# A change to a kernel

A Trainium2 kernel in Tile for eight cores. Each change is traced through the code before it is run; then its result is given, and at the end why.

## The inputs

From the reference program:

~~~python
D_MODEL = 1024
BATCH = 1
SEQ = 256
DEPTH = 2
CHUNK = 64
Q_BLOCK = 128
A_HEADS = 8
A_HEAD_DIM = 64
IDX_HEADS = 4
IDX_DIM = 64
TOPK_MAX = 256
B_HEADS = 4
B_HEAD_DIM = 64
C_HEADS = 8
C_HEAD_DIM = 64
REL_BUCKETS = 32
REL_MAX_DIST = 128
D_FF = 2816
N_EXPERTS = 8
TOP_K_EXPERTS = 2
D_FF_EXPERT = 3584
EPS = 1e-6
SUBLN_EPS = 1e-5
A_WIDTH = A_HEADS * A_HEAD_DIM
B_WIDTH = B_HEADS * 2 * B_HEAD_DIM
C_WIDTH = C_HEADS * C_HEAD_DIM
BRANCH_WIDTHS = (A_WIDTH, B_WIDTH, C_WIDTH)
MIX_WIDTH = A_WIDTH + B_WIDTH + C_WIDTH
N_BRANCHES = 3
IN_SIZES = (A_WIDTH, A_WIDTH, A_WIDTH,
            IDX_HEADS * IDX_DIM, IDX_DIM, IDX_HEADS,
            B_WIDTH, B_WIDTH, B_WIDTH,
            C_WIDTH, C_WIDTH, C_WIDTH,
            N_BRANCHES * D_MODEL)
IN_WIDTH = sum(IN_SIZES)
N_DENSE = (DEPTH + 1) // 2
N_MOE = DEPTH // 2
kernel_name = "hybrid_dsa_diff_stickbreak_moe_block"
_drawn_inputs = setup_float32
def setup_float32(seed: int = 0) -> dict:
    key = jax.random.key(0)
    ks = jax.random.split(key, 24)
    nrm = jax.random.normal
    f32 = jnp.float32
    w_br = jnp.concatenate(
        [nrm(ks[7 + j], (DEPTH, w, D_MODEL), f32) * w ** -0.5 for j, w in enumerate(BRANCH_WIDTHS)],
        axis=1)
    return {
        "x": nrm(ks[0], (BATCH, SEQ, D_MODEL), f32),
        "c": nrm(ks[1], (BATCH, D_MODEL), f32),
        "w_ada": nrm(ks[2], (DEPTH, D_MODEL, 6 * D_MODEL), f32) * 0.5 * D_MODEL ** -0.5,
        "b_ada": nrm(ks[3], (DEPTH, 6 * D_MODEL), f32) * 0.02,
        "norm1_g": 1.0 + 0.02 * nrm(ks[4], (DEPTH, D_MODEL), f32),
        "norm2_g": 1.0 + 0.02 * nrm(ks[5], (DEPTH, D_MODEL), f32),
        "w_in": nrm(ks[6], (DEPTH, D_MODEL, IN_WIDTH), f32) * D_MODEL ** -0.5,
        "w_br": w_br,
        "w_out": nrm(ks[10], (DEPTH, D_MODEL, D_MODEL), f32) * D_MODEL ** -0.5,
        "rel_bias": nrm(ks[11], (REL_BUCKETS, A_HEADS + B_HEADS), f32) * 0.5,
        "lam_params": nrm(ks[12], (DEPTH, 4, B_HEAD_DIM), f32) * 0.1,
        "subln_g": 1.0 + 0.02 * nrm(ks[13], (DEPTH, 2 * B_HEAD_DIM), f32),
        "ffn_w1": nrm(ks[14], (N_DENSE, D_MODEL, D_FF), f32) * D_MODEL ** -0.5,
        "ffn_w3": nrm(ks[15], (N_DENSE, D_MODEL, D_FF), f32) * D_MODEL ** -0.5,
        "ffn_w2": nrm(ks[16], (N_DENSE, D_FF, D_MODEL), f32) * D_FF ** -0.5,
        "router_w": nrm(ks[17], (N_MOE, D_MODEL, N_EXPERTS), f32) * D_MODEL ** -0.5,
        "router_b": nrm(ks[18], (N_MOE, N_EXPERTS), f32) * 0.01,
        "moe_w1": nrm(ks[19], (N_MOE, N_EXPERTS, D_MODEL, D_FF_EXPERT), f32) * D_MODEL ** -0.5,
        "moe_w3": nrm(ks[20], (N_MOE, N_EXPERTS, D_MODEL, D_FF_EXPERT), f32) * D_MODEL ** -0.5,
        "moe_w2": nrm(ks[21], (N_MOE, N_EXPERTS, D_FF_EXPERT, D_MODEL), f32) * D_FF_EXPERT ** -0.5,
        "final_g": 1.0 + 0.02 * nrm(ks[22], (D_MODEL,), f32),
    }
def setup_float32(seed=0):
    import zlib
    import numpy as np
    out = dict(_drawn_inputs(seed))
    spreads = {}
    factors = {'norm1_g': 4.492,
     'norm2_g': 2.927,
     'lam_params': 3.734,
     'subln_g': 7.828,
     'router_b': 23.502,
     'final_g': 7.994}
    for name, (base, spread) in spreads.items():
        noise = np.random.default_rng([zlib.crc32(name.encode()), seed]).standard_normal(out[name].shape)
        drawn = base * np.exp(spread * noise) if base else spread * noise
        out[name] = __import__('jax').numpy.asarray(drawn.astype(out[name].dtype))
    for name, factor in factors.items():
        out[name] = (out[name] * factor).astype(out[name].dtype)
    return out
def setup_inputs():
    return {k: jnp.asarray(v).astype(jnp.bfloat16) for k, v in setup_float32(0).items()}
~~~

## The kernel

This version passes the check below. Parts that the changes do not touch are left out, as marked.

~~~python
import math
import numpy as np
import ml_dtypes
import concourse.bass as bass
from concourse import mybir
from concourse.kernels.custom_comms.mesh import (
    tile_mesh_allgather_device,
    tile_mesh_alltoall_device,
)
DBG = None
ALL = [list(range(8))]
AX = ("core_a", "core_b", "hbm")
BF = mybir.dt.bfloat16
F16 = mybir.dt.float16
F32 = mybir.dt.float32
ACT = mybir.ActivationFunctionType
OP = mybir.AluOpType
X = mybir.AxisListType.X
NEG = -1.0e30
TAKEN = -3.0e38
AHEAD = 3
BL0 = 1280 + 512
CAP = 104
BUCKETS = [(15, -256, -91), (14, -90, -64), (13, -63, -46), (12, -45, -32), (11, -31, -23), (10, -22, -16),
# ... lines 25 to 28 left out
QI, KI, WI, KA = (0, 0), (0, 256), (0, 320), (0, 324)
QCB, KCB, V0 = (2, 0), (2, 128), (2, 256)
def input_shard_spec():
    return {
        "ffn_w1": (None, None, AX),
        "ffn_w3": (None, None, AX),
        "ffn_w2": (None, AX, None),
        "moe_w1": (None, AX, None, None),
        "moe_w3": (None, AX, None, None),
        "moe_w2": (None, AX, None, None),
        "x": (None, AX, None),
    }
def _consts():
# ... lines 42 to 64 left out
    f32 = np.concatenate([ident, tri, rep, h1, np.tile(key + 1.0, (128, 1))], 1).astype(np.float32)
# ... lines 66 to 73 left out
def kernel(tc, ins, outs):
    nc = tc.nc
    out = outs[0]
    V, S, T, G = nc.vector, nc.scalar, nc.tensor, nc.gpsimd
# ... lines 78 to 83 left out
    def dump(name, ap, core_shape=None):
        if DBG is None:
            return
        t = nc.dram_tensor("dbg_" + name, list(ap.shape), ap.dtype)
        nc.scalar.dma_start(out=t[:], in_=ap)
        DBG[name] = "dbg_" + name
    import contextlib
    with contextlib.ExitStack() as es:
        one = es.enter_context(tc.sbuf_pool(name="one", bufs=1))
        mw = es.enter_context(tc.sbuf_pool(name="mw", bufs=14))
        wk = es.enter_context(tc.sbuf_pool(name="wk", bufs=1))
        ps = es.enter_context(tc.psum_pool(name="ps", bufs=3))
        pt = es.enter_context(tc.psum_pool(name="pt", bufs=5))
        dr = es.enter_context(tc.tile_pool(name="dr", bufs=1, space=bass.MemoryType.DRAM))
        def psum(name):
            return ps.tile([128, 512], F32, tag="ps", name=name)
        def psa(name):
            return pt.tile([128, 512], F32, tag="pt", name=name)
        blob = one.tile([128, 2568], BF, name="blob")
        pack, bmask, cf = blob[:, 0:768], blob[:, 768:1280], blob[:, 1280:2568].bitcast(F32)
        vec = one.tile([42, 128], BF, name="vec")
        brow = one.tile([96, 128], BF, name="brow")
        crow = one.tile([8, 128], BF, name="crow")
        xrow = one.tile([32, 1024], BF, name="xrow")
        lim = one.tile([128, 258], F32, name="lim")
        onehot = one.tile([32, 512], BF, name="onehot")
        relb = one.tile([32, 12], BF, name="relb")
        nc.scalar.dma_start(out=crow[:], in_=ins["c"][0].rearrange("(k m) -> k m", m=128))
        nc.sync.dma_start(out=blob[:, 0:128], in_=cst["blob"][:, 0:128])
        warm = one.tile([128, 1], F32, name="warm")
# ... lines 114 to 117 left out
        G.dma_start(out=vec[0:16], in_=ins["norm1_g"].rearrange("l (k m) -> (l k) m", m=128))
        G.dma_start(out=vec[16:32], in_=ins["norm2_g"].rearrange("l (k m) -> (l k) m", m=128))
        G.dma_start(out=vec[32:40], in_=ins["final_g"].rearrange("(k m) -> k m", m=128))
        G.dma_start(out=vec[40:42], in_=ins["subln_g"][:, :])
        G.dma_start(out=relb[:], in_=ins["rel_bias"][:, :])
        G.dma_start(out=onehot[:], in_=cst["onehot"][:, :])
        def logexp():
            tc.keep_in_program_order(S.preload_act_table_set("natural_log_exp_and_others"))
        ada, win, wx = [None, None], [None, None], [None, None]
        def slot(name, a, b):
            return mw.tile([128, a, b], BF, tag="mw", name=name)
        bulk, more = [], [0]
        SYNC = mybir.DependencyInfo(mybir.DependencyClass.Sync, mybir.DependencyReason.DATA)
        def load(dst, src):
            d = nc.sync.dma_start(out=dst, in_=src)
            ahead = 6 if len(bulk) < 9 else AHEAD + more[0]
            if len(bulk) >= ahead:
                tc.add_manual_dep(d.ins, bulk[-ahead].ins.name, SYNC, reason="bulk loads leave the rings to the exchanges")
            bulk.append(d)
        def load_k(dst, src, parts=1):
            n = 8 // parts
            for q in range(parts):
                load(dst[:, q * n:q * n + n, :], src[:, q * n:q * n + n, :])
        def load_ada(l, part):
            src = ins["w_ada"][l].rearrange("(k p) n -> p k n", p=128)
            if part == 0:
                ada[l] = (slot(f"ada{l}_0", 8, 256), slot(f"ada{l}_1", 8, 512))
                load_k(ada[l][0], src[:, :, bass.ds(pid * 256, 256)], 2)
            else:
                load_k(ada[l][1], src[:, :, bass.ds(pid * 512 + 2048, 512)], 4)
        def load_in(l, between=None):
            src = ins["w_in"][l].rearrange("(k p) n -> p k n", p=128)
            w = win[l] = [slot(f"win{l}_{i}", 8, 512) for i in range(3)] + [slot(f"win{l}_3", 8, 384)]
            qa = ((1, 0, 0, 512, None),)
            for ti, dst, off, n, idx in ((0, 0, 1536, 324, None), (0, 324, 512, 128, head)) + qa * l + (
                                         (2, 128, 3908, 64, pid), (2, 192, 2372, 64, pid), (2, 0, 3396, 64, pid), (2, 64, 1860, 64, pid),
                                         (2, 256, 1024, 64, pid), (2, 320, 4420, 64, pid), (2, 384, 2884, 128, head)) + qa * (1 - l) + (
                                         (3, 0, 4932, 384, pid),):
                if (ti, dst) == (2, 256) and between is not None:
                    between()
                s = src[:, :, off:off + n] if idx is None else src[:, :, bass.ds(idx * n + off, n)]
                load_k(w[ti][:, :, dst:dst + n], s, 4 if n > 128 else n // 64)
        def load_br(l):
            t = [slot(f"wb{l}_{j}", 4, 1024) for j in range(3)]
            o = [slot(f"wo{l}_{j}", 4, 1024) for j in range(2)]
            wx[l] = (t, o)
            for dst, src in zip((t[2], t[1], t[0], o[0], o[1]), (ins["w_br"][l, 1024:], ins["w_br"][l, 512:1024], ins["w_br"][l, 0:512],
                                                                 ins["w_out"][l, 0:512], ins["w_out"][l, 512:])):
                for q in range(4):
                    load(dst[:, q, :], src[128 * q:128 * q + 128, :])
        load_ada(0, 0)
        load(blob[:, BL0:BL0 + 264], cst["blob"][:, BL0:BL0 + 264])
        nc.sync.dma_start(out=lim[:], in_=cst["lim"][bass.ds(pid, 1), :].to_broadcast([128, 258]))
        load_in(0, lambda: load(blob[:, 384:BL0], cst["blob"][:, 384:BL0]))
        load(blob[:, 128:384], cst["blob"][:, 128:384])
        load(blob[:, BL0 + 264:2568], cst["blob"][:, BL0 + 264:2568])
        load_ada(0, 1)
        wr = one.tile([128, 8, 8], BF, name="wr")
        load(wr[:], ins["router_w"][0].rearrange("(k p) e -> p k e", p=128))
        br = one.tile([32, 8], BF, name="br")
        load(br[:], ins["router_b"][:, :].to_broadcast([32, 8]))
        lamp = one.tile([128, 2, 256], BF, name="lamp")
        load(lamp[:], ins["lam_params"].rearrange("l a d -> (l a d)").unsqueeze(0).to_broadcast([128, 512]))
        more[0] = 1
        load_br(0)
        more[0] = 0
        fw1 = slot("fw1", 8, 352)
        fw3 = slot("fw3", 8, 352)
        fw2 = slot("fw2", 3, 1024)
        load_k(fw1, ins["ffn_w1"][0].rearrange("(k p) n -> p k n", p=128), 4)
        load_k(fw3, ins["ffn_w3"][0].rearrange("(k p) n -> p k n", p=128), 4)
        for b in range(2):
            load(fw2[:, b, :], ins["ffn_w2"][0, 128 * b:128 * b + 128])
        load(fw2[0:96, 2, :], ins["ffn_w2"][0, 256:352])
        load_ada(1, 0)
        load_ada(1, 1)
        load_in(1)
        load_br(1)
        moe_src = {n: ins[n][0, 0] for n in ("moe_w1", "moe_w3", "moe_w2")}
        def load_moe(n, i):
            t = slot(f"{n}_{i}", 8, 512)
            src = moe_src[n][:, i * 512:(i + 1) * 512].rearrange("(k p) n -> p k n", p=128)
            for q in range(4):
                load(t[:, 2 * q:2 * q + 2, :], src[:, 2 * q:2 * q + 2, :])
            return t
# ... lines 203 to 208 left out
        def w2_block(f, n):
            j = n // 2 * 28 + f
            return moe2[j // 16][:, j % 16, n % 2 * 128:n % 2 * 128 + 128]
# ... lines 212 to 215 left out
        monest = one.tile([128, 128], F32, name="mones")
        G.memset(monest[:], -1.0)
        mones = monest[:]
        eps6 = one.tile([128, 1], F32, name="eps6")
        G.memset(eps6[:], 1e-6)
        eps5 = one.tile([128, 1], F32, name="eps5")
        G.memset(eps5[:], 1e-5)
        cps = ps.tile([128, 8], BF, tag="ps", name="cpsum")
        T.transpose(cps[:], crow[:], ident[0:8, 0:8])
        sc_c = one.tile([128, 8, 2], BF, name="sc_c")
        csil = one.tile([128, 8], F32, name="csil")
        S.activation(csil[:], cps[:], ACT.Silu)
        logexp()
        V.tensor_copy(sc_c[:, :, 0], csil[:])
        V.tensor_tensor(sc_c[:, :, 1], csil[:], sc_c[:, :, 0], OP.subtract)
        vps = ps.tile([128, 96], BF, tag="ps", name="vps")
        T.transpose(vps[:], brow[:], ident[0:96, 0:96])
        bada = one.tile([128, 96], F32, name="bada")
        V.tensor_copy(bada[:], vps[:])
        def ada_mm(l, part):
            p = psum("ada")
            n = 2 + 2 * part
            mine = one.tile([128, n], F32, name=f"mine{l}{part}")
            for f in range(n):
                for k in range(8):
                    T.matmul(p[:, 2 * f:2 * f + 2], lhsT=ada[l][part][:, k, f * 128:f * 128 + 128], rhs=sc_c[:, k, :], start=k == 0, stop=k == 7)
            pv = p[:, 0:2 * n].rearrange("p (j t) -> p j t", t=2)
            V.tensor_tensor(mine[:], pv[:, :, 0], bada[:, bass.ds(vpid * n + (48 * l + 16 * part), n)], OP.add)
            V.tensor_tensor(mine[:], pv[:, :, 1], mine[:], OP.add)
            return mine
        modt = [[one.tile([128, 8, 2 + 2 * q], F32, name=f"mod{l}{q}") for q in range(2)] for l in range(2)]
        mod = {}
        for l in range(2):
            for j in range(6):
                mod[6 * l + j] = modt[l][j // 2 and 1][:].rearrange("p r f -> p (r f)")[:, 8 * (j if j < 2 else j - 2):8 * (j if j < 2 else j - 2) + 8]
        xt = one.tile([128, 8, 32], F32, name="xt")
        xps = ps.tile([128, 8, 32], BF, tag="ps", name="xps")
        for k in range(8):
            T.transpose(xps[:, k, :], xrow[:, k * 128:(k + 1) * 128], ident[0:32, 0:32])
        V.tensor_copy(xt[:], xps[:])
        vps = ps.tile([128, 42], BF, tag="ps", name="vps")
        T.transpose(vps[:], vec[:], ident[0:42, 0:42])
        vt = one.tile([128, 42], F32, name="vt")
        V.tensor_copy(vt[:], vps[:])
        n1g = [vt[:, 0:8], vt[:, 8:16]]
        n2g = [vt[:, 16:24], vt[:, 24:32]]
        fg = vt[:, 32:40]
        sub = [vt[:, 40:41], vt[:, 41:42]]
        nlam = []
        qbd = one.tile([128, 4, 128], F32, name="qbd")
        G.memset(qbd[:], 0.0)
        def bc(ap8):
            return ap8.unsqueeze(2).to_broadcast([128, 8, 32])
        HALVES = ((0, 4), (4, 8))
        THIRDS = ((0, 3), (3, 6), (6, 8))
        def rms(parts=HALVES):
            sq = wk.tile([128, 8, 32], F32, tag="y0", name="sq")
            sqs = wk.tile([128, 3, 32], F32, name="sqs")
            sp = psum("sp")
            for i, (n0, n1) in enumerate(parts):
                hf = slice(n0, n1)
                V.tensor_tensor(sq[:, hf, :], xt[:, hf, :], xt[:, hf, :], OP.mult)
                V.tensor_reduce(sqs[:, i, :], sq[:, hf, :].rearrange("p k t -> p t k"), axis=X, op=OP.add)
                T.matmul(sp[:, 0:32], lhsT=mones, rhs=sqs[:, i, :], start=i == 0, stop=i == len(parts) - 1)
            r = wk.tile([128, 32], F32, name="rstd")
            S.activation(r[:], sp[:, 0:32], ACT.Ln, scale=-1.0 / 1024, bias=eps6[:])
            S.activation(r[:], r[:], ACT.Exp, scale=-0.5)
            return r[:].unsqueeze(1).to_broadcast([128, 8, 32])
        @contextlib.contextmanager
        def exchange(*tiles):
            with tc.collective(replica_groups=ALL, shared_outs=[t[:] for t in tiles], sems=len(tiles)) as cc:
                sems = iter(cc.sems)
                def send(tile_, src, pattern=None, dst=None):
                    sem = next(sems)
                    kw = {"repeat": pattern} if pattern else {"rearrange": "R P S F -> S P R F"}
                    inc = cc.remote_dma_broadcast_einops(tile_[:] if dst is None else dst, src, remote_sem=sem, **kw)
                    cc.wait_inc(sem, inc, acquire=[tile_[:]])
                yield send
        def pair(parts, x):
            V.tensor_copy(parts[0], x)
            if len(parts) == 2:
                V.tensor_tensor(parts[1], x, parts[0], OP.subtract)
        def norm_mod(gain, scl, shf, npr=2, parts=HALVES):
            a = wk.tile([128, 8], F32, name="again")
            V.scalar_tensor_tensor(a[:], scl, 1.0, gain, OP.add, OP.mult)
            r = rms(parts)
            h = wk.tile([128, 8, 32], F32, name="hown")
            V.tensor_tensor(h[:], xt[:], bc(a[:]), OP.mult)
            hb = [wk.tile([128, 8, 32], F16, name=f"hb{i}") for i in range(max(npr, 1))]
            def half(i):
                hf = slice(4 * i, 4 * i + 4)
                b = shf[:, hf].unsqueeze(2).to_broadcast([128, 4, 32])
                V.tensor_tensor(h[:, hf, :], h[:, hf, :], r[:, hf, :], OP.mult)
                V.tensor_tensor(hb[0][:, hf, :], h[:, hf, :], b, OP.add)
                return hf, b
            if npr == 0:
                V.tensor_tensor(h[:], h[:], r, OP.mult)
                V.tensor_tensor(h[:], h[:], bc(shf), OP.add)
                for i in range(2):
                    S.copy(hb[0][:, 4 * i:4 * i + 4, :], h[:, 4 * i:4 * i + 4, :])
                return h, hb, None
            hg = [wk.tile([128, 4, 256], F16, name=f"hg0{i}") for i in range(2)] + [wk.tile([128, 8, 256], F16, name="hg1")]
            pat = "R p k t -> S p k R t"
            with exchange(*hg) as send:
                for i in range(2):
                    hf, b = half(i)
                    send(hg[i], hb[0][:, hf, :], pat, hg[i][:].rearrange("p k (r t) -> p k r t", r=8))
                V.tensor_tensor(h[:], h[:], bc(shf), OP.add)
                V.tensor_tensor(hb[1][:], h[:], hb[0][:], OP.subtract)
                send(hg[2], hb[1][:], pat, hg[2][:].rearrange("p k (r t) -> p k r t", r=8))
            return h, hb, lambda pr, k: hg[2][:, k, :] if pr else hg[k // 4][:, k % 4, :]
        def acc(out_, lhs, rhs, seq):
            for i, x in enumerate(seq):
                T.matmul(out_, lhsT=lhs(*x), rhs=rhs(*x), start=i == 0, stop=i == len(seq) - 1)
        def mixer(l):
            w = win[l]
            h, hb, hg = norm_mod(n1g[l], mod[6 * l + 1], mod[6 * l], parts=THIRDS if l else HALVES)
            dump(f"h{l}", h[:])
            KP = [(pr, k) for pr in range(2) for k in range(8)]
            NO = 2 if l == 0 else 1
            def proj(p, c, n, seq=KP):
                acc(p, lambda pr, k: w[c[0]][:, k, c[1]:c[1] + n], lambda pr, k: hg(pr, k), seq)
            p = psum("qi")
            for i in range(4):
                acc(p[0:64, i * 32:(i + 1) * 32], lambda pr, k: w[0][:, k, 64 * i:64 * i + 64], lambda pr, k: hb[pr][:, k, :], KP)
            acc(p[0:32, 128:132], lambda pr, k: hb[pr][:, k, :], lambda pr, k: w[0][:, k, 320:324], KP)
            qi = wk.tile([64, 128], F32, name="qi")
            V.tensor_copy(qi[:], p[0:64, 0:128])
            wit = wk.tile([32, 4], F32, name="wit")
            V.tensor_copy(wit[:], p[0:32, 128:132])
            T.matmul(p[:, 132:136], lhsT=rep[0:32, :], rhs=wit[:], start=True, stop=True)
            wi4 = wk.tile([128, 4], F32, name="wi4")
            wi = wk.tile([128, 1], F32, name="wi")
            V.tensor_tensor(wi4[:], p[:, 132:136], h1hot, OP.mult)
            V.tensor_reduce(wi[:], wi4[:], axis=X, op=OP.add)
            def queries_a():
                p = psum("qa")
                for j in range(4):
                    acc(p[:, j * 32:(j + 1) * 32], lambda pr, k: w[1][:, k, 128 * j:128 * j + 128], lambda pr, k: hb[pr][:, k, :], KP)
                for j in range(2):
                    for i in range(2):
                        S.activation(qbd[64 * i:64 * i + 64, j:j + 3:2, (2 * j + i) * 32:(2 * j + i) * 32 + 32],
                                     p[64 * i:64 * i + 64, 0:128].rearrange("p (j t) -> p j t", t=32)[:, j:j + 3:2, :], ACT.Copy, scale=0.125)
            if l == 1:
                queries_a()
            kag = wk.tile([128, 8, 128], F32, tag="x0", name="kag")
            vag = wk.tile([128, 2, 8, 64], F32, tag="x1", name="vag")
            crv = wk.tile([128, 8, 32], F32, name="crv")
            brv = wk.tile([128, 8, 32], F32, name="brv")
            grv = wk.tile([128, 8, 3, 32], F32, tag="x3", name="grv")
            gates = grv[:].rearrange("p r f t -> p (r f) t")
            with exchange(kag, vag, grv, crv, brv, *(modt[0][1:] if l == 0 else ())) as send:
                pk = psum("ki")
                proj(pk[0:64, 0:256], KI, 64)
                ki = wk.tile([64, 256], F32, name="ki")
                V.tensor_copy(ki[:], pk[0:64, 0:256])
                pa = psum("ka")
                acc(pa[:, 0:128], lambda pr, k: w[0][:, k, 324:452], lambda pr, k: hg(pr, k)[:, bass.ds(thalf * 128, 128)], KP)
                kas = wk.tile([128, 128], F32, name="kas")
                S.copy(kas[:], pa[:, 0:128])
                send(kag, kas[:], "R p f -> S p R f")
                pd = psum("dots")
                T.matmul(pd[:, 0:256], lhsT=qi[:], rhs=ki[:], start=True, stop=True)
                rw = wk.tile([128, 256], F32, tag="y0", name="rw")
                V.tensor_scalar(rw[:], pd[:, 0:256], 0.0, wi[:], OP.max, OP.mult)
                p = psum("score")
                T.matmul(p[:, 0:256], lhsT=rep, rhs=rw[:], start=True, stop=True)
                sc = wk.tile([128, 256], F32, tag="y1", name="sc")
                V.tensor_tensor(sc[:], p[:, 0:256], lim[:, 0:256], OP.add)
                m8 = wk.tile([128, 8], F32, name="m8")
                for _ in range(8):
                    V.max(m8[:], sc[:])
                    V.match_replace(sc[:], m8[:], sc[:], TAKEN)
                mk = wk.tile([128, 256], BF, name="mk")
                V.tensor_scalar(mk[:], sc[:], TAKEN, NEG, OP.not_equal, OP.mult)
                kcb = wk.tile([128, 256], F32, name="kcb")
                qcb = wk.tile([128, 256], F32, name="qcb")
                p = psum("kcb")
                proj(p[:, 0:256], KCB, 128)
                S.copy(kcb[:], p[:, 0:256])
                p = psum("qcb")
                proj(p[:, 0:256], QCB, 128)
                S.activation(qcb[:], p[:, 0:256], ACT.Copy, scale=0.125)
                if l == 0:
                    queries_a()
                z = psa("z")
                T.matmul(z[:, 0:256], lhsT=kcb[0:64, 0:128], rhs=qcb[0:64, 0:256], start=True, stop=False)
                T.matmul(z[:, 0:256], lhsT=ident, rhs=cm0, start=False, stop=True)
                T.matmul(z[:, 256:384], lhsT=kcb[0:64, 128:256], rhs=qcb[0:64, 128:256], start=True, stop=False)
                T.matmul(z[:, 256:384], lhsT=ident, rhs=cm1, start=False, stop=True)
                sp = wk.tile([128, 384], F32, tag="x7", name="sp")
                S.activation(sp[:], z[:, 0:384], ACT.Abs)
                zs = wk.tile([128, 384], F32, name="zs")
                S.copy(zs[:], z[:, 0:384])
                S.activation(sp[:], sp[:], ACT.Exp, scale=-1.0)
                S.activation(sp[:], sp[:], ACT.Ln, bias=1.0)
                V.scalar_tensor_tensor(sp[:], zs[:], 0.0, sp[:], OP.max, OP.add)
                sb = psa("sb")
                BLK = ((1, 0, 256), (0, 256, 128))
                for a, c, n in BLK:
                    T.matmul(sb[:, c:c + n], lhsT=qcb[64:128, a * 128:(a + 1) * 128], rhs=kcb[64:128, 0:n], start=True, stop=False)
                    T.matmul(sb[:, c:c + n], lhsT=anti, rhs=bmask[:, a * 256:a * 256 + n], start=False, stop=False)
                    T.matmul(sb[:, c:c + n], lhsT=anti, rhs=biasB[:, a, 0:n], start=False, stop=True)
                nmB = wk.tile([128, 2], F32, name="nmB")
                smB = wk.tile([128, 2], F32, name="smB")
                eB = wk.tile([128, 384], F32, name="eB")
                for i, (a, c, n) in enumerate(BLK):
                    V.tensor_reduce(nmB[:, i:i + 1], sb[:, c:c + n], axis=X, op=OP.max, negate=True)
                pv = psum("v")
                def proj_v(a):
                    acc(pv[:, a * 256:(a + 1) * 256], lambda pr, k: hg(pr, k)[:, a * 128:(a + 1) * 128], lambda pr, k: w[2][:, k, 256:512], KP)
                proj_v(0)
                proj_v(1)
                pv3 = pv[:, :].rearrange("p (a n) -> p a n", a=2)
                vas = wk.tile([128, 2, 64], F32, name="vas")
                S.copy(vas[:], pv3[:, :, 0:64])
                send(vag, vas[:], "R p b d -> S p b R d")
                vc = wk.tile([128, 2, 2, 64], F32, name="vc")
                vb = wk.tile([128, 2, 128], F32, name="vb")
# ... lines 435 to 437 left out
                if l == 0:
                    send(modt[0][1], ada_mm(0, 1)[:], "R p f -> S p R f")
                    for i in range(2):
                        pr = wk.tile([128, 2, 64], F32, name="lpr")
                        tc.keep_in_program_order(V.tensor_tensor(pr[:], lamp[:, i, :].rearrange("p (a b d) -> p a b d", a=2, b=2)[:, :, 0, :],
                                        lamp[:, i, :].rearrange("p (a b d) -> p a b d", a=2, b=2)[:, :, 1, :], OP.mult))
                        sm = wk.tile([128, 2], F32, name="lsm")
                        V.tensor_reduce(sm[:], pr[:], axis=X, op=OP.add)
                        S.activation(sm[:], sm[:], ACT.Exp)
                        t = one.tile([128, 1], F32, name=f"nlam{i}")
# ... lines 448 to 451 left out
                GP = KP[0:8 * NO]
                gt = wk.tile([128, 8, 3, 32], F32, tag="x2", name="gt")
                def gate(j):
                    p = psum("gate")
                    proj(p[:, 0:256], (3, 128 * j), 128, GP)
                    S.activation(gt[:, :, j, :], p[:, 0:256].rearrange("p (s t) -> p s t", t=32), ACT.Exp, scale=-1.0)
                gate(0)
                sa = psa("sa")
                for g in range(2):
                    for j in range(2):
                        T.matmul(sa[:, g * 256:(g + 1) * 256], lhsT=qbd[:, 2 * g + j, :], rhs=kag[:, 4 * g + 2 * j:4 * g + 2 * j + 2, :].rearrange("p r t -> p (r t)"),
                                 start=g + j == 0, stop=False, skip_group_check=True)
                    T.matmul(sa[:, g * 256:(g + 1) * 256], lhsT=anti32, rhs=biasA[:, g, :], start=False, stop=False, skip_group_check=True)
                for g in range(2):
                    T.matmul(sa[:, g * 256:(g + 1) * 256], lhsT=ident, rhs=mk[:], start=False, stop=True, skip_group_check=True)
                nm = wk.tile([128, 2], F32, name="nmA")
                V.tensor_reduce(nm[:], sa[:, :].rearrange("p (g k) -> p g k", g=2), axis=X, op=OP.max, negate=True)
                R = psa("R")
                for c, n, terms in ((256, 128, ((tri, 256, 0, 128),)), (0, 256, ((tri, 0, 0, 256), (mones, 256, 128, 128)))):
# ... lines 471 to 473 left out
                wc = wk.tile([128, 384], F32, name="wc")
                for i, (a, c, n) in enumerate(BLK):
                    S.activation(eB[:, c:c + n], sb[:, c:c + n], ACT.Exp, bias=nmB[:, i:i + 1], accum_out=smB[:, i:i + 1])
                e = wk.tile([128, 2, 256], F32, tag="x5", name="eA")
                sm = wk.tile([128, 2], F32, name="smA")
# ... lines 479 to 493 left out
                pTb = wk.tile([128, 384], F32, name="pTb")
# ... lines 495 to 497 left out
                pTa = wk.tile([128, 2, 2, 128], F32, name="pTa")
# ... lines 499 to 503 left out
                ob = psa("ob")
                T.matmul(ob[:, 0:256], lhsT=vb[:, 0, :], rhs=pTb[:, 0:256], start=True, stop=False)
                T.matmul(ob[:, 128:256], lhsT=vb[:, 1, :], rhs=pTb[:, 256:384], start=False, stop=True)
                bs = wk.tile([128, 8, 32], F32, name="bs")
                V.tensor_copy(bs[:].rearrange("p r t -> p (r t)"), ob[:, 0:256])
                send(brv, bs[:])
                S.activation(gtf, gtf, ACT.Ln, bias=1.0)
                oc = psa("oc")
                T.matmul(oc[:, 0:256], lhsT=vc[:, 0].rearrange("p i d -> p (i d)"), rhs=wc[:, 0:256], start=True, stop=False)
                T.matmul(oc[:, 128:256], lhsT=vc[:, 1].rearrange("p i d -> p (i d)"), rhs=wc[:, 256:384], start=False, stop=True)
                cs = wk.tile([128, 8, 32], F32, tag="y2", name="cs")
                S.copy(cs[:].rearrange("p r t -> p (r t)"), oc[:, 0:256])
# ... lines 516 to 523 left out
                oah = [wk.tile([128, 4, 32], F16, name=f"oa{i}") for i in range(NO)]
# ... lines 525 to 528 left out
                def pin(x):
                    return tc.keep_in_program_order(x)
                och = [wk.tile([128, 4, 32], F16, name=f"oc{i}") for i in range(NO)]
                obr = wk.tile([128, 4, 32], F32, name="obr")
                pin(V.tensor_tensor(obr[:], brv[:, 0::2, :], brv[:, 1::2, :], OP.add))
                osq = wk.tile([128, 4, 32], F32, name="osq")
# ... lines 535 to 540 left out
                p = psa("oss")
                T.matmul(p[:, 0:128], lhsT=mones, rhs=osq[:].rearrange("p h t -> p (h t)"), start=True, stop=True)
                S.activation(osq[:].rearrange("p h t -> p (h t)"), p[:, 0:128], ACT.Ln, scale=-1.0 / 128, bias=eps5[:])
                S.activation(osq[:], osq[:], ACT.Exp, scale=-0.5)
                pin(V.tensor_tensor(obr[:], obr[:], osq[:], OP.mult))
                V.tensor_scalar(obr[:], obr[:], sub[l], 1.0 - (0.8 - 0.6 * math.exp(-0.3 * l)), OP.mult, OP.mult)
                obh = [wk.tile([128, 4, 32], F16, name=f"ob{i}") for i in range(NO)]
                pair([o[:] for o in obh], obr[:])
            if DBG is not None:
                for nm_, t_ in (("oa", oah), ("ob", obh), ("oc", och)):
                    f = wk.tile([128, 4, 32], F32, name="dbgo")
                    V.tensor_tensor(f[:], t_[0][:], t_[NO - 1][:], OP.add)
                    dump(f"{nm_}{l}", f[:])
            mm = wk.tile([128, 3, 8, 32], F32, tag="x6", name="mm")
            mp = wk.tile([128, NO, 8, 32], F16, name="mp")
            CP = [(pr, c) for pr in range(NO) for c in range(4)]
            wo = [psum("wo0"), psa("wo1")]
            def out_proj(i):
                for q in range(2):
                    for n in range(4):
                        for pr in range(NO):
                            for k in range(4 * i, 4 * i + 4):
                                T.matmul(wo[q][:, n * 32:n * 32 + 32], lhsT=wx[l][1][i][:, k % 4, (4 * q + n) * 128:(4 * q + n) * 128 + 128], rhs=mp[:, pr, k, :],
                                         start=i + n + pr + k == 0, stop=i == 1 and n == 3 and pr == NO - 1 and k == 7, skip_group_check=True)
            for j, o in ((0, oah), (2, och), (1, obh)):
                for i in range(2):
                    p = (psum, psa)[i](f"br{j}")
                    f = slice(4 * i, 4 * i + 4)
                    for n in range(4):
                        acc(p[:, n * 32:n * 32 + 32], lambda pr, c: wx[l][0][j][:, c, (4 * i + n) * 128:(4 * i + n) * 128 + 128], lambda pr, c: o[pr][:, c, :], CP)
                    V.tensor_tensor(mm[:, j, f], p[:, 0:128].rearrange("p (n t) -> p n t", t=32), gates[:, 8 * j + 4 * i:8 * j + 4 * i + 4, :], OP.mult)
                    if j == 2:
# ... lines 573 to 581 left out
            for q in range(2):
                f = slice(4 * q, 4 * q + 4)
                d = wk.tile([128, 4, 32], F32, name=f"do{q}")
                V.tensor_tensor(d[:], wo[q][:, 0:128].rearrange("p (n t) -> p n t", t=32), mod[6 * l + 2][:, f].unsqueeze(2).to_broadcast([128, 4, 32]), OP.mult)
                V.tensor_tensor(xt[:, f], xt[:, f], d[:], OP.add)
            dump(f"xa{l}", xt[:])
# ... lines 588 to 590 left out
        fps = psum("fps")
        tc.keep_in_program_order(T.matmul(fps[0:12, :], lhsT=relb[:], rhs=onehot[:], start=True, stop=True))
        fsb = one.tile([12, 512], BF, name="fsb")
        V.tensor_copy(fsb[:], fps[0:12, :])
        fdr = dr.tile([12, 512], BF, name="fdr")
        nc.scalar.dma_start(out=fdr[:], in_=fsb[:])
        biasA = one.tile([128, 2, 256], BF, name="biasA")
        biasB = one.tile([128, 2, 256], BF, name="biasB")
        def skew(dst, row, start, n):
            src = fdr[bass.ds(row, 1), bass.ds(start, 256)]
            nc.scalar.dma_start(out=dst, in_=bass.AP(src.tensor, src.offset, [[1, n], [1, 256]]))
# ... lines 602 to 605 left out
        mixer(0)
        h, hb, hg = norm_mod(n2g[0], mod[4], mod[3])
        dump("h20", h[:])
        af = [wk.tile([128, 3, 256], F16, tag=f"x{7 + i}", name=f"af{i}") for i in range(2)]
        for b, n in enumerate((128, 128, 96)):
            p1, p3 = psum("f1"), psum("f3")
            for p, w in ((p1, fw1), (p3, fw3)):
                for pr in range(2):
                    for k in range(8):
                        T.matmul(p[0:n, 0:256], lhsT=w[:, k, b * 128:b * 128 + n], rhs=hg(pr, k), start=pr + k == 0, stop=pr * k == 7)
            s1 = wk.tile([128, 256], F32, tag="y2", name="s1")
            S.activation(s1[0:n], p1[0:n, 0:256], ACT.Silu)
# ... lines 618 to 620 left out
        rf = [wk.tile([128, 8, 32 * (n1 - n0)], F32, tag=("x2", "x3", "rf2")[q], name=f"rf{q}") for q, (n0, n1) in enumerate(THIRDS)]
        with exchange(*modt[1], *rf) as send:
            for q in range(2):
                send(modt[1][q], ada_mm(1, q)[:], "R p f -> S p R f")
            for q, (n0, n1) in enumerate(THIRDS):
                n_ = n1 - n0
                pf = wk.tile([128, 8, n_, 32], F32, tag=("x0", "x1", "x5")[q], name=f"pf{q}")
                for k in range(n0, n1):
                    p = psum("fo")
                    for pr in range(2):
                        for b, n in enumerate((128, 128, 96)):
                            T.matmul(p[:, 0:256], lhsT=fw2[0:n, b, k * 128:(k + 1) * 128], rhs=af[pr][0:n, b, :], start=pr + b == 0, stop=pr * b == 2)
                    (S.copy if k % 2 else V.tensor_copy)(pf[:, :, k - n0, :], p[:, 0:256].rearrange("p (s t) -> p s t", t=32))
                send(rf[q], pf[:].rearrange("p s k t -> p s (k t)"))
                d = wk.tile([128, n_, 32], F32, name=f"df{q}")
                V.tensor_reduce(d[:].rearrange("p k t -> p (k t)"), rf[q][:].rearrange("p r f -> p f r"), axis=X, op=OP.add)
                V.tensor_tensor(d[:], d[:], mod[5][:, n0:n1].unsqueeze(2).to_broadcast([128, n_, 32]), OP.mult)
                V.tensor_tensor(xt[:, n0:n1, :], xt[:, n0:n1, :], d[:], OP.add)
        dump("xm0", xt[:])
        mixer(1)
        wrf = one.tile([128, 8, 8], F32, name="wrf")
        tc.keep_in_program_order(V.tensor_copy(wrf[:], wr[:]))
        identh = one.tile([128, 128], F16, name="identh")
        V.tensor_copy(identh[:], ident)
        h, hb, _ = norm_mod(n2g[1], mod[10], mod[9], 0)
        dump("h21", h[:])
        hm = [wk.tile([128, 4, 2, 128], F16, tag=f"hg0{i}", name=f"hm{i}") for i in range(2)]
        wall = wk.tile([128, 2, 8], F32, name="wall")
        with exchange(*hm, wall) as send:
            for i in range(2):
                send(hm[i], hb[0][:, 4 * i:4 * i + 4, :].rearrange("p k (a q) -> p k a q", a=2), "R p k a q -> S p k a R q",
                     hm[i][:].rearrange("p k a (r q) -> p k a r q", r=8))
            p = psum("rl")
# ... lines 654 to 656 left out
            rl = wk.tile([16, 2, 8], F32, name="rl")
            def b8(ap):
                return ap.to_broadcast([16, 2, 8])
            V.tensor_tensor(rl[:], p[0:16, 0:16].rearrange("p (a e) -> p a e", a=2), br[0:16].unsqueeze(1).to_broadcast([16, 2, 8]), OP.add)
            dump("rl", rl[:])
            m8 = wk.tile([16, 2, 8], F32, name="rm8")
            for a in range(2):
                V.max(m8[:, a, :], rl[:, a, :])
            ex = wk.tile([16, 2, 8], F32, name="ex")
            V.tensor_tensor(ex[:], rl[:], b8(m8[:, :, 0:1]), OP.subtract)
            S.activation(ex[:], ex[:], ACT.Exp)
            ge = wk.tile([16, 2, 8], F32, name="ge")
            V.tensor_tensor(ge[:], rl[:], b8(m8[:, :, 1:2]), OP.is_ge)
            V.tensor_tensor(ge[:], ge[:], ex[:], OP.mult)
            gs = wk.tile([16, 2, 1], F32, name="gs")
            V.tensor_reduce(gs[:, :, 0], ge[:], axis=X, op=OP.add)
            V.reciprocal(gs[:], gs[:])
            cb = wk.tile([16, 2, 8], F32, name="cb")
# ... lines 675 to 677 left out
        ht = wk.tile([128, 2, 1024], F16, tag="x1", name="ht")
        for a in range(2):
            p = ps.tile([128, 1024], F16, tag="ps", name="htp")
# ... lines 681 to 683 left out
        w2t = wk.tile([128, 2], F32, name="w2t")
        V.tensor_copy(w2t[:].unsqueeze(2), wall[:, :, bass.ds(vpid, 1)])
        seln = wk.tile([128, 2], F32, name="seln")
        V.tensor_scalar(seln[:], w2t[:], 0.0, -1.0, OP.is_gt, OP.mult)
        sel = wk.tile([128, 2], F32, name="sel")
        V.tensor_scalar(sel[:], w2t[:], 0.0, None, OP.is_gt)
        p = psum("pos")
        tc.keep_in_program_order(T.matmul(p[:, 0:2], lhsT=tri, rhs=sel[:], start=True, stop=False))
        T.matmul(p[:, 1:2], lhsT=mones, rhs=seln[:, 0:1], start=False, stop=False)
        T.matmul(p[:, 0:2], lhsT=mones, rhs=seln[:], start=False, stop=True)
        slot1 = wk.tile([128, 2], F32, name="slot1")
        V.scalar_tensor_tensor(slot1[:], p[:, 0:2], 1.0, sel[:], OP.add, OP.mult)
        G1 = wk.tile([128, 2, CAP], F16, name="G1")
        for a in range(2):
            V.tensor_scalar(G1[:, a, :], iota1[:, 0:CAP], slot1[:, a:a + 1], None, OP.is_equal)
        hx = wk.tile([128, 8, CAP], F16, tag="wc", name="hx")
# ... lines 700 to 705 left out
        GwT = wk.tile([CAP, 256], F16, name="GwT")
        Gw = wk.tile([128, 2, CAP], F16, name="Gw")
        p = ps.tile([128, 256], F16, tag="ps", name="gwp")
# ... lines 709 to 713 left out
        p = psum("cnt")
        T.matmul(p[:, 0:16], lhsT=mones, rhs=wall[:].rearrange("p a e -> p (a e)"), start=True, stop=True)
        cn = wk.tile([128, 8], F32, name="cn")
        V.tensor_reduce(cn[:], p[:, 0:16].rearrange("p (a e) -> p e a", a=2), axis=X, op=OP.add)
        most = wk.tile([128, 1], F32, name="most")
        V.tensor_reduce(most[:], cn[:], axis=X, op=OP.min, negate=True)
        mosti = wk.tile([128, 1], mybir.dt.int32, name="mosti")
        V.tensor_copy(mosti[:], most[:])
        am = one.tile([128, 28, CAP], BF, tag="am", name="am")
        for i in range(7):
# ... lines 724 to 728 left out
            s1 = wk.tile([128, 4 * CAP], F32, tag="x7", name="s1m")
# ... lines 730 to 732 left out
        def scatter(y, wts, n, n0, pw):
            p = psa("sct")
            for q, (yy, ww) in enumerate(zip(y, wts)):
                T.matmul(p[:, 0:256], lhsT=yy, rhs=ww, start=q == 0, stop=q == len(y) - 1)
            dst = pw[:, :, n - n0, :].rearrange("p r (a q) -> p r a q", a=2)
            (S.copy if n % 2 else V.tensor_copy)(dst, p[:, 0:256].rearrange("p (a r q) -> p r a q", a=2, r=8))
        def add_in(rv, n0, n1):
            p = psum("rp")
            c = 32 * (n1 - n0)
            for r in range(8):
                T.matmul(p[:, 0:c], lhsT=ident, rhs=rv[:, r, :], start=r == 0, stop=r == 7)
            d = wk.tile([128, n1 - n0, 32], F32, tag="y1", name="dx")
            V.tensor_tensor(d[:], p[:, 0:c].rearrange("p (k t) -> p k t", t=32), mod[11][:, n0:n1].unsqueeze(2).to_broadcast([128, n1 - n0, 32]), OP.mult)
            V.tensor_tensor(xt[:, n0:n1], xt[:, n0:n1], d[:], OP.add)
        rvm = [wk.tile([128, 8, 32 * (n1 - n0)], BF, tag=("x2", "x3", "rf2")[i], name=f"rvm{i}") for i, (n0, n1) in enumerate(THIRDS)]
        yt = wk.tile([128, 2, CAP], BF, tag="kcb", name="yt")
        ys = wk.tile([CAP, 2, 128], BF, tag="qcb", name="ys")
        with exchange(*rvm) as send:
            pw = {}
            def finish(n):
                i = n // 3
                n0, n1 = THIRDS[i]
                if n == n0:
                    pw[i] = wk.tile([128, 8, n1 - n0, 32], BF, tag=("x5", "pTa", "x0")[i], name=f"pwm{i}")
                tp = ps.tile([128, 128], BF, tag="ps", name="ytp")
                tc.keep_in_program_order(T.transpose(tp[0:CAP, :], yt[:, n % 2, :], ident))
                V.tensor_copy(ys[:, n % 2, :], tp[0:CAP, :])
                return lambda: scatter_block(n, i, n0, n1)
            def scatter_block(n, i, n0, n1):
                scatter([ys[:, n % 2, :]], [GwT[:]], n, n0, pw[i])
                if n == n1 - 1:
                    send(rvm[i], pw[i][:].rearrange("p s k t -> p s (k t)"))
                    if i < 2:
                        late.append((i, n0, n1))
# ... lines 767 to 780 left out
        def finish_rows(parts, before=None):
            yf = wk.tile([128, 8, 32], F32, name="hown")
            yp = [(psum, psa)[i](f"yp{i}") for i in range(2)]
            sq = wk.tile([128, 8, 32], F32, tag="y0", name="sq")
            sqs = wk.tile([128, 3, 32], F32, name="sqs")
            sp = psum("sp")
            for i, (n0, n1) in enumerate(parts):
# ... lines 788 to 792 left out
                T.matmul(sp[0:32, 0:1], lhsT=sqs[:, i, :], rhs=mones[:, 0:1], start=i == 0, stop=i == len(parts) - 1)
                V.tensor_tensor(yf[:, hf, :], xt[:, hf, :], fg[:, hf].unsqueeze(2).to_broadcast([128, n1 - n0, 32]), OP.mult)
                for k in range(n0, n1):
                    T.transpose(yp[k // 4][0:32, k % 4 * 128:k % 4 * 128 + 128], yf[:, k, :], identf)
            r = wk.tile([32, 1], F32, name="rrow")
# ... lines 798 to 800 left out
            with exchange(*yg) as send:
                for i in range(2):
                    yr = wk.tile([32, 512], BF, tag=f"x{7 + i}", name=f"yr{i}")
# ... lines 804 to 808 left out
                    (nc.scalar if i else nc.sync).dma_start(out=out[0].rearrange("(r p) d -> p r d", p=32)[:, :, 512 * i:512 * i + 512], in_=yg[i][0:32])
        finish_rows(THIRDS, lambda: add_in(rvm[2], 6, 8))
        dump("xm1", xt[:])
        REST = 256 - CAP
        RH = REST // 2
        over = nc.values_load(mosti[0:1, 0:1], min_val=0, max_val=256)
        with tc.If(over > CAP):
            G2 = wk.tile([128, 2, REST], F16, tag="G1", name="G2")
            p = ps.tile([128, 512], F16, tag="ps", name="gwp2")
            GwT2 = wk.tile([RH, 2, 256], F16, tag="x5", name="GwT2")
# ... lines 819 to 825 left out
            hx2 = wk.tile([128, 8, REST], F16, tag="x2", name="hx2")
# ... lines 827 to 832 left out
            for f in range(28):
# ... lines 834 to 841 left out
                s1 = wk.tile([128, REST], F32, tag="x7", name="s1b")
                S.activation(s1[:], p1[:, 0:REST], ACT.Silu)
                am2 = wk.tile([128, REST], BF, tag="x8", name="am2")
# ... lines 845 to 848 left out
            y2 = wk.tile([RH, 2, 1024], BF, tag="x0", name="y2")
# ... lines 850 to 852 left out
            pw2 = wk.tile([128, 8, 8, 32], BF, tag="hg1", name="pw2")
            for n in range(8):
                scatter([y2[:, q, n * 128:n * 128 + 128] for q in range(2)], [GwT2[:, q, :] for q in range(2)], n, 0, pw2)
            rv2 = wk.tile([128, 8, 256], BF, tag="hg00", name="rv2")
# ... lines 857 to 861 left out
~~~

## The check

Each version is built for the chip and then run in the instruction-level simulator with its race detector on. The run must end, and the outputs must be finite and agree with the reference within bounds. A version can fail by a data race, a semaphore race, a deadlock, NaN or inf, wrong values, a read of memory that it has not written, or a refusal by the build. The simulator fills memory that was never written with NaN and refuses most reads of bytes that still belong to an earlier tile. Tile gives a tile its slot at its first write; tiles of one tag take their slots in the order in which the code first writes them, while other ready work may be reordered; a deadlock over slots is found when the kernel is built.

## Change 1, to the kernel above

~~~diff
--- before.py
+++ after.py
@@ -264,6 +264,8 @@
         nlam = []
         qbd = one.tile([128, 4, 128], F32, name="qbd")
         G.memset(qbd[:], 0.0)
+        qi = one.tile([128, 4, 32], F32, name="qi")
+        G.memset(qi[:], 0.0)
         def bc(ap8):
             return ap8.unsqueeze(2).to_broadcast([128, 8, 32])
         HALVES = ((0, 4), (4, 8))
@@ -336,11 +338,11 @@
             def proj(p, c, n, seq=KP):
                 acc(p, lambda pr, k: w[c[0]][:, k, c[1]:c[1] + n], lambda pr, k: hg(pr, k), seq)
             p = psum("qi")
-            for i in range(4):
-                acc(p[0:64, i * 32:(i + 1) * 32], lambda pr, k: w[0][:, k, 64 * i:64 * i + 64], lambda pr, k: hb[pr][:, k, :], KP)
+            for j in range(2):
+                acc(p[:, j * 32:(j + 1) * 32], lambda pr, k: w[0][:, k, 128 * j:128 * j + 128], lambda pr, k: hb[pr][:, k, :], KP)
             acc(p[0:32, 128:132], lambda pr, k: hb[pr][:, k, :], lambda pr, k: w[0][:, k, 320:324], KP)
-            qi = wk.tile([64, 128], F32, name="qi")
-            V.tensor_copy(qi[:], p[0:64, 0:128])
+            for i in range(2):
+                V.tensor_copy(qi[64 * i:64 * i + 64, i::2, :], p[64 * i:64 * i + 64, 0:64].rearrange("p (j t) -> p j t", t=32))
             wit = wk.tile([32, 4], F32, name="wit")
             V.tensor_copy(wit[:], p[0:32, 128:132])
             T.matmul(p[:, 132:136], lhsT=rep[0:32, :], rhs=wit[:], start=True, stop=True)
@@ -366,16 +368,16 @@
             gates = grv[:].rearrange("p r f t -> p (r f) t")
             with exchange(kag, vag, grv, crv, brv, *(modt[0][1:] if l == 0 else ())) as send:
                 pk = psum("ki")
-                proj(pk[0:64, 0:256], KI, 64)
-                ki = wk.tile([64, 256], F32, name="ki")
-                V.tensor_copy(ki[:], pk[0:64, 0:256])
+                acc(pk[:, 0:256], lambda pr, k: w[0][:, k, KI[1]:KI[1] + 64].unsqueeze(1).to_broadcast([128, 2, 64]), lambda pr, k: hg(pr, k), KP)
+                ki = wk.tile([128, 256], F32, name="ki")
+                V.tensor_copy(ki[:], pk[:, 0:256])
                 pa = psum("ka")
                 acc(pa[:, 0:128], lambda pr, k: w[0][:, k, 324:452], lambda pr, k: hg(pr, k)[:, bass.ds(thalf * 128, 128)], KP)
                 kas = wk.tile([128, 128], F32, name="kas")
                 S.copy(kas[:], pa[:, 0:128])
                 send(kag, kas[:], "R p f -> S p R f")
                 pd = psum("dots")
-                T.matmul(pd[:, 0:256], lhsT=qi[:], rhs=ki[:], start=True, stop=True)
+                T.matmul(pd[:, 0:256], lhsT=qi[:].rearrange("p h t -> p (h t)"), rhs=ki[:], start=True, stop=True)
                 rw = wk.tile([128, 256], F32, tag="y0", name="rw")
                 V.tensor_scalar(rw[:], pd[:, 0:256], 0.0, wi[:], OP.max, OP.mult)
                 p = psum("score")
~~~

### Trace

1. The diff, hunk by hunk.
 - Hunk 1: adds `qi`, a `one` tile [128, 4, 32] F32 (512 bytes per partition), zeroed by `G.memset(qi[:], 0.0)`.
 - Hunk 2: the query loop goes from four passes of 64 columns of `w[0]` into `p[0:64, ...]` to two passes of 128 columns into `p[:, j*32:(j+1)*32]`. The `wk` tile `qi` [64, 128] goes. Two `V.tensor_copy` calls write `qi[64*i:64*i+64, i::2, :]`.
 - Hunk 3: `pk[:, 0:256]` is accumulated with a broadcast stationary operand of shape [128, 2, 64]. `ki` becomes [128, 256]. The dots matmul contracts over 128 partitions, with `qi` flattened as `(h t)`.

2. Name `qi`. Does `mixer` still assign it, which would make it an unbound local? The removed line `qi = wk.tile([64, 128], ...)` was the printed assignment. The new lines in `mixer` only index `qi`, so it resolves to the enclosing tile. Hunk 1 runs before the call `mixer(0)`. The strings `psum("qi")` and `QI` are other names. Some lines of `mixer` are left out and nothing is claimed about them.

3. The query columns, run by hand. `load_in` puts 324 columns into `w[0]` at 0, so columns 0 to 255 hold four heads of 64.
 - j=0: stationary columns 0:128, output `p[:, 0:32]`. Partitions 0 to 63 hold head 0 and partitions 64 to 127 hold head 1.
 - j=1: columns 128:256, output `p[:, 32:64]`, with heads 2 and 3 by the same halves.
 - Each pass has 16 matmuls over KP, `start` at the first and `stop` at the last. K=128, M=128, N=32.

4. PSUM bits in that bank. `start` at j=1 clears the bits of the whole bank on all four quadrants. Does that harm j=0? Its group has had its last matmul by then, and the Trainium skill, on PSUM, says that only bits are cleared and the data stay. The weight group at `p[0:32, 128:132]` and the later `p[:, 132:136]` are each opened after the earlier group is complete and use other columns. No open group is cut.

5. The copies into `qi`.
 - i=0: source `p[0:64, 0:64]` as (j t), shape [64, 2, 32]; destination `qi[0:64, 0::2, :]`, heads 0 and 2, shape [64, 2, 32].
 - i=1: source `p[64:128, 0:64]`; destination `qi[64:128, 1::2, :]`, heads 1 and 3.
 - Source block j goes to head 2j+i, which is what step 3 placed there. The columns read, 0:64, are all written on all 128 partitions by the two passes.
 - VectorE may read PSUM and write SBUF. There is one tensor input per copy, so the rules about two inputs in different quadrants do not arise. Starts at partitions 0 and 64 are quadrant starts, dim 0 steps one row, and the later steps stay within the 128-element row.

6. Zeros and reuse across layers. The other half of each head's column block is needed as zero. `G.memset` covers the whole tile, GpSimd writes SBUF only, and Tile orders it before the V writes to the same tile. In `mixer(1)` the same two copies overwrite exactly the same regions: [0:64, heads 0, 2] and [64:128, heads 1, 3]. The complementary regions are never written again. Can the second layer's copies overtake the first layer's dots matmul, which reads `qi`? The tile is the same object, so Tile tracks that write-after-read and emits the wait. The zeros therefore hold for both layers.

7. The key projection. `w[0][:, k, 256:320]` is [128, 64]; `unsqueeze(1)` makes [128, 1, 64]; the broadcast makes [128, 2, 64] with a zero step in the middle. Stationary columns 0 to 63 and 64 to 127 both carry the 64 key weights. Output partitions d and 64+d of `pk` both hold key channel d. Moving operand `hg(pr, k)` is [128, 256] F16, output 256 fp32 columns, 1 KiB of a 2 KiB bank.
 Is a stationary operand with two free dimensions legal? The skill's SBUF page describes an operand as one start address with step and count pairs, up to a 4-D layout, taking partitions from dim 0 alone. Here dim 0 is the plain 128 partitions and the later steps are 0 and 1 element, so the access stays in its row. A read may repeat elements. The column count is 128, the array's width. Fast weight load is taken automatically for 128 non-fp32 columns, and the skill bounds the column step at -1,023 to 1,024; it does not say how a zero-step two-level pattern is split into chunks. That point rests on the builder and stays as residual risk under H.

8. The copy to `ki`. `V.tensor_copy(ki[:], pk[:, 0:256])` reads [128, 256], every element of which step 7's sixteen matmuls wrote. `ki` is 1,024 bytes per partition, as before on 64 partitions; the language reserves those bytes on all partitions either way. `qi` is 512 bytes in `one` where 512 left `wk`. No net growth in space.

9. The dots matmul. `qi[:].rearrange("p h t -> p (h t)")` is contiguous: h has step 32 and count 4, t has step 1, so 128 columns. K is 128 for both operands, both F32. Row 32h+t of `pd` is the sum over 128 partitions. For h=0, partitions 0 to 63 give q·k and partitions 64 to 127 give 0 times finite `ki`, which is 0. For h=3 the upper half gives q·k against the duplicated keys. The old layout also had row 32i+t for head i, so `rep`, `h1hot` and `wi` match unchanged. Adding exact zeros keeps the fp32 values, so the top-k choice should not move.

10. Slots and order. The `ps` tag still sees its first writes in the order qi, (qa when l=1), ki, ka, dots, score, kcb, qcb; no tile was added to or removed from that tag. `p` is now released after one more V copy, with no dependency backwards: the copies wait only on T and on the earlier writers and readers of `qi`. No collective, semaphore or `send` line changed. PSUM reads by V and later T writes to the same bank (`p[:, 132:136]`) are serialised by Tile's bank tracking. No cycle and no unordered pair appears.

11. Weighing. Indices, zeros, head order and lifetimes are all closed by printed lines. The riskiest new access is the broadcast stationary read `.unsqueeze(1).to_broadcast([128, 2, 64])`; the operand form of step and count pairs with partitions from dim 0 admits it, and the bytes are the loaded columns 256:320. The remaining doubt is a refusal of that operand by the build. The forecast is a pass.

Verdict before the run: it passes the check (chance of passing: 82 in 100).

### Result

The version was refused by the build.

~~~text
AssertionError: matmul: the stationary operand (lhsT) lowers to [[4096, 128], [0, 2], [1, 64]], which must be a [K, M] pattern with exactly one free dimension (got 3 dims including the partition dim); slice or rearrange lhsT so its free dims merge (the compiler back end: "RHS AP can only have one free dimension")
~~~

## Trying a fix

The message refuses a stationary operand that lowers to [[4096, 128], [0, 2], [1, 64]]. That is `w[0][:, k, KI[1]:KI[1] + 64].unsqueeze(1).to_broadcast([128, 2, 64])`: 4096 is the tile's row of 8 times 512 elements, 128 the partitions, and [0, 2] the repeat. A repeat of step 0 cannot merge with 64 elements of step 1, so two free dimensions remain where `lhsT` may have one. The change's new `acc` line for `pk` set it off. The repair can put the 64 key channels on both partition halves with plain 64-column operands. Two groups, into `pk[0:64]` and `pk[64:128]`, do this without another tile. The other changed stationary operands pass: `w[0]` is sliced to 128 adjacent columns, and the flattened `qi` merges to one dimension.

~~~diff
--- before.py
+++ after.py
@@ -369,5 +369,6 @@
             with exchange(kag, vag, grv, crv, brv, *(modt[0][1:] if l == 0 else ())) as send:
                 pk = psum("ki")
-                acc(pk[:, 0:256], lambda pr, k: w[0][:, k, KI[1]:KI[1] + 64].unsqueeze(1).to_broadcast([128, 2, 64]), lambda pr, k: hg(pr, k), KP)
+                for i in range(2):
+                    proj(pk[64 * i:64 * i + 64, 0:256], KI, 64)
                 ki = wk.tile([128, 256], F32, name="ki")
                 V.tensor_copy(ki[:], pk[:, 0:256])
~~~

Each `lhsT` is now [128, 64] with one free dimension. The second group's `start` touches only the quadrants of partitions 64 to 127, and the first group is already complete, so all of `pk[:, 0:256]` is written before the copy to `ki`. The count rises from 16 to 32 matmuls, with no added tile. The new risk is an output that starts at partition 64, which the Trainium skill's TensorE page allows as a column tile. A pass is likely. Chance of passing: 88 in 100.

The patched version passed the check.

The run confirms that the build takes the two 64-column groups and that the outputs agree with the reference; the patched version was not run on a chip. The patch cures the fault for the check: no printed `lhsT` has a zero step any more, and the 128-partition dots contraction stays. It gives up the single 128-column group for the keys, at 32 matmuls instead of 16. No other printed place needs mending.

## Why change 1 failed

Outside DoubleRow mode, the build takes a matmul's `lhsT` only as partitions plus one free dimension after merging. This rule comes from the refusal itself; the SBUF page of the Trainium skill describes a general operand layout, which is looser. Two free dimensions of more than one element each merge only where the outer step equals the inner step times the inner count; here that would be 64, and the outer step is 0. Before the change, `proj` sliced 64 adjacent columns of `w[0]`, a single run, so the rule was met.

On a chip. The build refuses this version, so no program exists and nothing reaches a chip.

The trace in hindsight. Step 7 went wrong. It asked "Is a stationary operand with two free dimensions legal?" at the right line, then answered from the general pattern, as if a layout open to operands in general were open to `lhsT`. Step 11 repeated this with "the operand form of step and count pairs with partitions from dim 0 admits it". It rightly named a refusal of that operand by the build as the remaining doubt, but still forecast a pass.

The printed code gave a hint, not the rule: every other printed `lhsT` is one plain run or is flattened first, such as `vc[:, 0].rearrange("p i d -> p (i d)")`, and the diff itself flattens `qi` with `"p h t -> p (h t)"`. The head placement, zeros and dots arithmetic in steps 3 to 6 and 9 hold on a recount, and the patched version keeps those lines.

To carry over. When a change hands a matmul a broadcast or multi-dimensional `lhsT`, write out its [step, count] pairs and check that the free dimensions merge into one. A zero-step repeat in front of a run of 64 does not, so produce the duplicate with plain operands, here by one matmul group for each half of the output partitions.
